# A change to a kernel

A Trainium2 kernel in raw Bass. Each change is traced through the code before it is run; then its result is given, and at the end why.

## The inputs

From the reference program:

~~~python
D_MODEL = 1024
BATCH = 1
SEQ = 512
DEPTH = 1
CONV_DIM = 1024
CONV_KERNEL = 31
CONV_PAD = (CONV_KERNEL - 1) // 2
N_HEADS = 16
N_KV_HEADS = 4
HEAD_DIM = 64
ATTN_DIM = N_HEADS * HEAD_DIM
KV_DIM = N_KV_HEADS * HEAD_DIM
WINDOW = 128
BLOCK = 128
NEG_INF = -1e30
N_BRANCH = 2
IN_DIM = 2 * CONV_DIM + ATTN_DIM + 2 * KV_DIM + N_BRANCH * D_MODEL
PEER_HEADS = 8
PEER_KEY_DIM = 256
PEER_HALF = PEER_KEY_DIM // 2
N_KEYS = 128
N_EXPERTS = N_KEYS * N_KEYS
PEER_TOPK = 16
TOKEN_CHUNK = 128
EPS = 1e-6
MEM_LEN = 256
RMS_EPS = 1e-6
RW_HEADS = 8
RW_HEAD_DIM = 64
RW_WIDTH = RW_HEADS * RW_HEAD_DIM
DECAY_LORA = 64
AAA_LORA = 64
LNX_EPS = 64e-5
L2_EPS = 1e-12
SW_HEADS = 8
SW_KV_HEADS = 2
SW_GROUP = SW_HEADS // SW_KV_HEADS
SW_HEAD_DIM = 64
SW_WIDTH = SW_HEADS * SW_HEAD_DIM
SW_KV_WIDTH = SW_KV_HEADS * SW_HEAD_DIM
ROPE_THETA = 10000.0
NEG_INF_2 = -1e30
X_HEADS = 4
X_HEAD_DIM = 128
X_WIDTH = X_HEADS * X_HEAD_DIM
N_BRANCHES = 3
IN_WIDTH = sum(IN_SPLITS)
def setup_inputs(seed=0):
    out = dict(first_inputs(seed))
    for name, value in second_inputs(seed + 1).items():
        if name != "x":
            out[name + "_2"] = value
    return out
def setup_inputs(seed=0):
    import zlib
    import numpy as np
    out = dict(_drawn_inputs(seed))
    spreads = {}
    factors = {'norm1_g': 3.339,
     'conv_ln_g': 3.606,
     'conv_ln_b': 3.997,
     'attn_sink': 40.536,
     'norm2_g': 2.754,
     'mem_norm_g_2': 8.0,
     'w2_2': 4.456,
     'a0_2': 3.966,
     'k_k_2': 15.091,
     'k_a_2': 3.148,
     'lnx_g_2': 10.707,
     'lnx_b_2': 49.207,
     'q_norm_g_2': 23.892,
     'k_norm_g_2': 23.555,
     'sinks_2': 200.0,
     'xq_norm_g_2': 8.0,
     'xk_norm_g_2': 8.0}
    for name, (base, spread) in spreads.items():
        noise = np.random.default_rng([zlib.crc32(name.encode()), seed]).standard_normal(out[name].shape)
        drawn = base * np.exp(spread * noise) if base else spread * noise
        out[name] = __import__('jax').numpy.asarray(drawn.astype(out[name].dtype))
    for name, factor in factors.items():
        out[name] = (out[name] * factor).astype(out[name].dtype)
    return out
~~~

## The kernel

This version passes the check below. Parts that the changes do not touch are left out, as marked.

~~~python
from contextlib import ExitStack
from itertools import zip_longest
import numpy as np
import concourse.bass as bass
from concourse import mybir
F32 = mybir.dt.float32
F32R = mybir.dt.float32r
U32 = mybir.dt.uint32
I32 = mybir.dt.int32
ALU = mybir.AluOpType
ACT = mybir.ActivationFunctionType
AXX = mybir.AxisListType.X
P = 128
T = 512
TT = T // P
D = 1024
# ... lines 17 to 20 left out
RING = 4
# ... lines 22 to 24 left out
PH, TOPK, NKEYS = 8, 16, 128
# ... lines 26 to 43 left out
    at = 0
    for n, count in UNITS:
# ... lines 46 to 51 left out
    at, out = 0, {}
# ... lines 53 to 58 left out
        self.tensor, (self.at, self.width) = tensor, offsets(widths)
# ... lines 60 to 67 left out
        self.eng, self.sem, self.count = eng, sem, 0
# ... lines 69 to 92 left out
    nc.tensor.matmul(to, left[0], right[0], start=start, stop=False)
    nc.tensor.matmul(to, left[0], right[1], start=False, stop=False)
    return nc.tensor.matmul(to, left[1], right[0], start=False, stop=stop)
# ... lines 96 to 101 left out
        self.arrived = [ctx.enter_context(nc.semaphore(f"weights_arrived{s}")) for s in range(RING)]
# ... lines 103 to 145 left out
    def wait(self, pe, u, i=0):
# ... lines 147 to 153 left out
        self.stage = st.sb("stage", [P, 2, T])
        self.step = self.taken = self.sent = self.early = self.before = 0
# ... lines 156 to 162 left out
        for _ in range(min(steps, DT * self.limit - self.step)):
# ... lines 164 to 195 left out
        self.marks, self.before = [], self.done
# ... lines 197 to 202 left out
        def _(pe):
            fill.pe(pe, DT * FILL2)
        @block.scalar
        def _(act):
            fill.act(act, fill.done)
        @block.sync
        def _(sp):
            fill.sp(sp)
            fill.wait_stored(sp)
        @block.gpsimd
        def _(pool):
            fill.w.low_parts(pool)
# ... lines 215 to 219 left out
class Stage:
# ... lines 221 to 234 left out
    def sb(self, name, shape, dt=F32):
        return self.ctx.enter_context(self.nc.sbuf_tensor(f"{self.name}_{name}", shape, dt))
    def sem(self, name):
        self.sems.append(self.nc.alloc_semaphore(name=f"{self.name}_{name}", num=Stage.free.pop(0)))
        return self.sems[-1]
    def block(self):
        return self.nc.Block()
def norm_to_T(nc, w, bank, name, x, tiles, gain, ident, xT, prefetch, scaled=None, row_gain=None, fill=None,
              steps=0):
# ... lines 244 to 246 left out
        at = f % per_bank * width
# ... lines 248 to 251 left out
        junk = st.sb("junk", [P, D])
# ... lines 253 to 303 left out
            def _(sp):
                if fill is None:
                    w.load(sp, prefetch)
                else:
                    fill.sp(sp)
            @block.gpsimd
            def _(pool):
                if fill is not None:
                    w.low_parts(pool)
def attention(nc, bank, name, units, *, scale, sink, ident, out, group, dim,
              fill, fill_steps, out_low=None):
    B = 4
# ... lines 316 to 318 left out
    with Stage(nc, name) as st:
# ... lines 320 to 322 left out
        diag = st.sb("diag", [P, B, P])
        top = st.sb("top", [P, B])
# ... lines 325 to 329 left out
        scores_ready, biased, top_ready = st.sem("scores_ready"), st.sem("biased"), st.sem("top_ready")
        negtop_ready, exp_ready, full_ready = st.sem("negtop_ready"), st.sem("exp_ready"), st.sem("full_ready")
        recip_ready, diag_ready, turned = st.sem("recip_ready"), st.sem("diag_ready"), st.sem("turned")
# ... lines 333 to 335 left out
        with st.block() as block:
# ... lines 337 to 377 left out
            def _(dve):
# ... lines 379 to 418 left out
                def keep(g):
                    dve.wait_ge(out_ready, group * (g + 1))
                    src = bank[4 + g % 2][:].rearrange("p (a t) -> p a t", t=P)[:, 0:group // per]
# ... lines 422 to 427 left out
                for i in range(n + 6):
                    rows = [maximum(i)] if i < n else []
# ... lines 430 to 436 left out
            def _(act):
                def exps(i):
# ... lines 439 to 446 left out
                    nc.scalar.activation(prob[:, b, 0:k], logit[:, b, 0:k] if has_bias else bank[i % 2][:, 0:k], ACT.Exp,
                                         bias=negtop[:, b:b + 1], scale=scale,
                                         accum_out=total[:, b:b + 1]).then_inc(exp_ready, 1)
                def keep(i):
# ... lines 451 to 454 left out
                    nc.scalar.activation(probT[:, i % 2, 0:k], bank[2 + i % 2][:, 0:k], ACT.Copy).then_inc(turned_kept, 1)
# ... lines 456 to 464 left out
            def _(sp):
                fill.sp(sp)
            @block.gpsimd
            def _(pool):
                fill.w.low_parts(pool)
def turn_tiles(nc, w, bank, name, pairs, ident, prefetch):
    with Stage(nc, name) as st:
        turned, kept = st.sem("turned"), st.sem("kept")
        with st.block() as block:
            @block.sync
            def _(sp):
                w.load(sp, prefetch)
            @block.tensor
            def _(pe):
                for n, (sources, _) in enumerate(pairs):
                    if n >= 6:
                        pe.wait_ge(kept, n - 5)
                    for j, s in enumerate(sources):
                        mm = nc.tensor.transpose(bank[n % 6][:, j * P:(j + 1) * P], s, ident)
                    mm.then_inc(turned, 1)
            @block.scalar
            def _(act):
                for n, (sources, to) in enumerate(pairs):
                    act.wait_ge(turned, n + 1)
                    if n:
                        act.wait_ge(kept, n)
                    src = bank[n % 6][:, 0:len(sources) * P]
# ... lines 492 to 498 stand in the diff
        z_store = nc.dram_tensor("z1_store", (FILL1, P, T), F32, kind="Internal").ap()
        with ExitStack() as inner:
            conv = split_tensor(nc, inner, "convT", [P, DT, T])
            convT = conv.whole
            qkvT = inner.enter_context(nc.sbuf_tensor("qkvT", [P, 12, T], F32))
            hT = split_tensor(nc, inner, "hT", [P, DT, T])
# ... lines 505 to 530 left out
            at = lambda g: (slice(None), slice(4 * (g % 2), 4 * (g % 2) + 4), slice((g // 2) * P, (g // 2 + 1) * P))
# ... lines 532 to 536 left out
        with ExitStack() as inner:
            mergedT = split_tensor(nc, inner, "mergedT", [P, DT, T])
            merge_first(nc, w, bank, z_store, attnT, mergedT)
            out_residual(nc, w, bank, "wout1", mergedT, x, first_unit("query") + RING, 0.5)
# ... lines 541 to 554 stand in the diff
def scale_sinks(nc, name, to, sink):
    with Stage(nc, name) as st, st.block() as block:
        @block.vector
        def _(dve):
            nc.vector.tensor_scalar(to[:], sink, float(HD ** 0.5), None, ALU.mult)
def project_first(nc, w, bank, cols, hT, qkvT, convT, fill):
    with Stage(nc, "z1") as st:
# ... lines 562 to 564 left out
        u0 = first_unit("z1")
        u_zero, gated, tap_done = st.sem("u_zero"), st.sem("gated"), st.sem("tap_done")
        with st.block() as block:
            @block.tensor
            def _(pe):
                def four_tiles(i):
                    for j in range(RING):
                        ring = w.wait(pe, u0 + j, i)
# ... lines 573 to 607 left out
            def _(sp):
                w.load(sp, first_unit("fill1") + RING)
                fill.sp(sp)
            @block.gpsimd
            def _(pool):
                nc.gpsimd.memset(u[:, :, 0:PAD], 0.0).then_inc(u_zero, 1)
                nc.gpsimd.memset(u[:, :, T + PAD:T + 2 * PAD], 0.0).then_inc(u_zero, 1)
                w.low_parts(pool)
# ... lines 616 to 685 left out
            def _(sp):
                fill.sp(sp)
            @block.gpsimd
            def _(pool):
                fill.w.low_parts(pool)
# ... lines 691 to 697 left out
        part = st.sb("part", [P, 2, 2, T])
        z_arrived = [st.sem(f"z_arrived{i}") for i in range(3)]
        conv_gated, gated, merged, high_ready = (st.sem(n) for n in ("conv_gated", "gated", "merged", "high_ready"))
        u0 = first_unit("wo")
# ... lines 702 to 722 left out
            def _(act):
                for n in range(DT):
                    w.finished(act, u0 + n)
            @block.gpsimd
            def _(pool):
                w.low_parts(pool)
# ... lines 729 to 745 left out
def out_residual(nc, w, bank, name, mergedT, x, prefetch, scale, store=None):
    with Stage(nc, name) as st:
        ready, added, stored = st.sem("ready"), st.sem("added"), st.sem("stored")
        u0 = first_unit(name)
        with st.block() as block:
            @block.sync
            def _(sp):
                w.load(sp, prefetch)
                if store is not None:
                    for t in range(TT):
                        sp.wait_ge(added, 2 * t + 2)
                        sp.dma_start(store[t * P:(t + 1) * P, :], x[:, t]).then_inc(stored, 16)
                    sp.wait_ge(stored, 16 * TT)
            @block.tensor
            def _(pe):
                for k in range(DT):
                    ring = w.wait(pe, u0 + k)
# ... lines 763 to 770 left out
            def _(act):
                for k in range(DT):
                    w.finished(act, u0 + k)
            @block.gpsimd
            def _(pool):
                w.low_parts(pool)
            @block.vector
            def _(dve):
                for n in range(2 * TT):
                    t, e = n // 2, n % 2
                    if n < 2 * TT - 1:
                        dve.wait_ge(ready, n + 1)
                    else:
# ... lines 784 to 799 stand in the diff
                    for j in range(RING):
                        ring = w.wait(pe, u0 + j, i)
                        if not first:
                            pe.wait_ge(query_kept, i * RING + (j - RING + 1))
                        for k in range(DT):
                            mm = product(nc, bank[j][:], ring[:, k], h2T[:, k], k == 0, k == DT - 1)
                        mm.then_inc(w.done, 1)
                    for j in range(RING):
                        pe.wait_ge(query_kept, i * RING + (j + 1))
                        if not first:
                            pe.wait_ge(score_kept, i * RING + (j - RING + 1))
# ... lines 811 to 816 left out
            def _(act):
                def four_tiles(i, first):
                    for j in range(RING):
# ... lines 820 to 822 left out
                        nc.scalar.activation(queryT[:, j], bank[j][:], ACT.Copy).then_inc(query_kept, 1)
                rounds(act, 3, four_tiles)
                four_tiles(3, False)
            @block.gpsimd
            def _(pool):
# ... lines 828 to 1019 stand in the diff
        ss, ms, rms, rstd = (st.sb(n, [P, TT]) for n in ("ss", "ms", "rms", "rstd"))
        squared, mean_ready, root_ready = st.sem("squared"), st.sem("mean_ready"), st.sem("root_ready")
        rstd_ready, normed = st.sem("rstd_ready"), st.sem("normed")
        with st.block() as block:
            @block.scalar
            def _(act):
                for t in range(TT):
                    if t:
                        act.wait_ge(squared, t)
                    nc.scalar.activation(junk[:], x[:, t], ACT.Square, accum_out=ss[:, t:t + 1]).then_inc(squared, 1)
                act.wait_ge(mean_ready, 1)
                nc.scalar.activation(rms[:], ms[:], ACT.Sqrt).then_inc(root_ready, 1)
            @block.vector
            def _(dve):
                dve.wait_ge(squared, TT)
                nc.vector.tensor_scalar(ms[:], ss[:], 1.0 / D, EPS, ALU.mult, ALU.add).then_inc(mean_ready, 1)
# ... lines 1036 to 1041 left out
def project_tiles(nc, w, bank, name, unit, count, src, takers, prefetch, loads=()):
    width = src.width
    with Stage(nc, name) as st:
        kept, loaded = st.sem("kept"), st.sem("loaded")
        u0 = first_unit(unit)
        with st.block() as block:
            @block.sync
            def _(sp):
                for to, of in loads:
                    sp.dma_start(to, of).then_inc(loaded, 16)
                w.load(sp, prefetch)
                if loads:
                    sp.wait_ge(loaded, 16 * len(loads))
            @block.tensor
            def _(pe):
                def four_tiles(i, first, count=RING):
                    for j in range(count):
                        ring = w.wait(pe, u0 + j, i)
# ... lines 1060 to 1077 left out
            def _(pool):
                w.low_parts(pool)
# ... lines 1080 to 1082 left out
        mm = nc.tensor.matmul(to[:, t * n:(t + 1) * n], tile[:, t * P:(t + 1) * P], selector, start=True, stop=True)
# ... lines 1084 to 1091 left out
def rms_over_partitions(nc, bank, name, tiles, gains, selector, ident, fill, steps):
    width, n = tiles[0].shape[-1], selector.shape[-1]
    columns = width // P * n
    with Stage(nc, name) as st:
        sq = st.sb("sq", [P, len(tiles), width])
        ms, root, rstd = (st.sb(k, [P, len(tiles) * columns]) for k in ("ms", "root", "rstd"))
        squared, summed, mean_ready, root_ready, rstd_ready, spread_ready, normed = (st.sem(k) for k in (
# ... lines 1099 to 1133 left out
            def _(sp):
                fill.sp(sp)
            @block.gpsimd
            def _(pool):
                fill.w.low_parts(pool)
def second_block(nc, ctx, w, bank, a, x, out, dump, load):
    cols_sb = ctx.enter_context(nc.sbuf_tensor("cols2", [P, sum(COLS2.values())], F32))
    const_sb = ctx.enter_context(nc.sbuf_tensor("const2", [P, sum(CONST2.values())], F32))
    cols, const = Columns(cols_sb, COLS2), Columns(const_sb, CONST2)
    ident = const.whole("ident")
# ... lines 1144 to 1150 left out
    st = ctx.enter_context(Stage(nc, "fill2"))
# ... lines 1152 to 1172 left out
        arrived, done = st.sem("arrived"), st.sem("done")
        @block.tensor
        def _(pe):
            fill.pe(pe, steps)
        @block.scalar
        def _(act):
            fill.begin(act)
            act.wait_ge(arrived, 16)
            for k in range(silu, n):
                nc.scalar.activation(z[:, k], z[:, k], ACT.Silu).then_inc(done, 1)
            fill.act(act)
        @block.sync
        def _(sp):
            assert fill.sent >= first + n
            fill.wait_stored(sp)
            sp.dma_start(z, fill.store[first:first + n].rearrange("n p t -> p n t")).then_inc(arrived, 16)
            fill.sp(sp)
        @block.gpsimd
        def _(pool):
            fill.w.low_parts(pool)
def memory_branch(nc, w, bank, a, cols, const, y, dump, load, fill):
    ident, ones = const.whole("ident"), const.whole("ones")
# ... lines 1195 to 1226 left out
        def _(dve):
            nc.vector.tensor_tensor(to[:], to[:], by, ALU.mult)
def sliding_branch(nc, w, bank, a, cols, const, y, dump, load, fill):
    ident = const.whole("ident")
# ... lines 1231 to 1241 left out
            def _(dve):
                nc.vector.tensor_scalar(sink8[:], cols.whole("sinks"), float(HD ** 0.5), None, ALU.mult)
# ... lines 1244 to 1264 left out
        pos = st.sb("pos", [P, T], I32)
        angle, turns, count, part, trig = (st.sb(n, [P, T]) for n in ("angle", "turns", "count", "part", "trig"))
# ... lines 1267 to 1269 left out
        step_done, reduced, trig_ready, swapped, taken = (st.sem(n) for n in (
            "step_done", "reduced", "trig_ready", "swapped", "taken"))
# ... lines 1272 to 1298 left out
            def _(pe):
                for i in range(5):
                    nc.tensor.matmul(bank[i][:], const.whole("swap"), z[:, i], start=True, stop=True).then_inc(swapped, 1)
                fill.pe(pe, 18)
            @block.scalar
            def _(act):
                fill.begin(act)
                for n, to in enumerate((sin, cos)):
                    act.wait_ge(reduced, n + 1)
                    nc.scalar.activation(to[:], trig[:], ACT.Sin).then_inc(trig_ready, 1)
                fill.act(act)
            @block.sync
            def _(sp):
                fill.sp(sp)
            @block.gpsimd
            def _(pool):
                fill.w.low_parts(pool)
def rwkv_branch(nc, w, bank, a, cols, const, hT, y, dump, load, fill):
    ident, halves = const.whole("ident"), const.whole("halves")
    with ExitStack() as s:
        sb = lambda n, shape: s.enter_context(nc.sbuf_tensor(f"rw_{n}", shape, F32))
# ... lines 1320 to 1323 left out
        B = sb("B", [P, 4, T])
# ... lines 1325 to 1339 left out
        S = sb("S", [P, T // CH + 1, 4, CH])
# ... lines 1341 to 1352 left out
        zero, step_done, mixed, tanh_ready = st.sem("zero"), st.sem("step_done"), st.sem("mixed"), st.sem("tanh_ready")
# ... lines 1354 to 1398 left out
            def _(sp):
                fill.sp(sp)
            @block.gpsimd
            def _(pool):
                fill.w.low_parts(pool)
# ... lines 1404 to 1428 left out
            def _(sp):
                fill.sp(sp)
            @block.gpsimd
            def _(pool):
                fill.w.low_parts(pool)
# ... lines 1434 to 1489 left out
            def _(sp):
                fill.sp(sp)
            @block.gpsimd
            def _(pool):
                fill.w.low_parts(pool)
def head(o):
    half, c = o // 4, o % 4
    return slice(half * HD, (half + 1) * HD), c, slice((2 * c + half) * HD, (2 * c + half + 1) * HD)
# ... lines 1498 to 1502 left out
    ident = const.whole("ident")
# ... lines 1504 to 1506 left out
        Tm, TmT, G = (st.sb(n, [P, 8, P]) for n in ("T", "TT", "G"))
        E, QA = (y[:, 2 * n:2 * n + 2].rearrange("p a (b c) -> p (a b) c", c=P) for n in range(2))
        step_done, products, turned, g_kept, filled = (st.sem(n) for n in (
            "step_done", "products", "turned", "g_kept", "filled"))
# ... lines 1511 to 1558 left out
            def _(sp):
                fill.sp(sp)
            @block.gpsimd
            def _(pool):
                fill.w.low_parts(pool)
        g_ready, d_ready, added, masked = (st.sem(n) for n in ("g_ready", "d_ready", "added", "masked"))
# ... lines 1565 to 1618 left out
            def _(sp):
                fill.sp(sp)
            @block.gpsimd
            def _(pool):
                fill.w.low_parts(pool)
# ... lines 1624 to 1649 left out
            def _(sp):
                fill.sp(sp)
            @block.gpsimd
            def _(pool):
                fill.w.low_parts(pool)
# ... lines 1655 to 1716 left out
            def _(act):
                fill.begin(act)
                fill.act(act)
            @block.sync
            def _(sp):
                fill.sp(sp)
            @block.gpsimd
            def _(pool):
                fill.w.low_parts(pool)
# ... lines 1726 to 1775 left out
            def _(act):
                fill.begin(act)
                act.wait_ge(y_ready, 1)
                nc.scalar.activation(y[:, :, here], bank[4][:].rearrange("p (c t) -> p c t", c=4), ACT.Copy
                                     ).then_inc(y_kept, 1)
                fill.act(act)
            @block.sync
            def _(sp):
                fill.sp(sp)
            @block.gpsimd
            def _(pool):
                fill.w.low_parts(pool)
# ... lines 1788 to 1793 left out
        step_done, summed, centred, squared, var_ready, root_ready = (st.sem(n) for n in (
            "step_done", "summed", "centred", "squared", "var_ready", "root_ready"))
# ... lines 1796 to 1840 left out
            def _(sp):
                fill.sp(sp)
            @block.gpsimd
            def _(pool):
                fill.w.low_parts(pool)
    dump("ya", y)
def merge_second(nc, w, bank, yT, y_low, z_store, mergedT):
    u0, g0 = first_unit("merge"), FILL2 - 24
# ... lines 1849 to 1854 left out
        part = st.sb("part", [P, 2, 2, T])
# ... lines 1856 to 1893 left out
            def _(pool):
                w.low_parts(pool)
# ... lines 1896 to 1921 left out
def program(nc, a, out, dump_to=None):
    dumped = []
    with ExitStack() as ctx:
        bank = [ctx.enter_context(nc.psum_tensor(f"bank{i}", [P, 512], F32)) for i in range(8)]
        w = Weights(nc, ctx, a["weights"])
        x = ctx.enter_context(nc.sbuf_tensor("x", [P, TT, D], F32))
        def dump(name, tensor):
# ... lines 1929 to 1933 left out
                def _(sp):
                    sp.dma_start(dump_to[name], tensor[:]).then_inc(s, 16)
                    sp.wait_ge(s, 16)
        def load(name, pairs):
            with Stage(nc, name) as st, st.block() as block:
                s = st.sem("arrived")
                @block.sync
                def _(sp):
                    for to, of in pairs:
                        sp.dma_start(to, of).then_inc(s, 16)
                    sp.wait_ge(s, 16 * len(pairs))
        with ExitStack() as one:
            cols_sb = one.enter_context(nc.sbuf_tensor("cols1", [P, sum(COLS1.values())], F32))
            const_sb = one.enter_context(nc.sbuf_tensor("const1", [P, sum(CONST1.values())], F32))
            rows = one.enter_context(nc.sbuf_tensor("rows1", [P, 2 * D], F32))
            subkeys = one.enter_context(nc.sbuf_tensor("subkeys", [P, 2, NKEYS], F32))
# ... lines 1950 to 1956 stand in the diff
    ident = np.eye(P)
    r, s3 = np.arange(P)[:, None], np.arange(3 * P)[None, :]
    dist = np.abs(r + P - s3).astype(np.float64)
    dist[dist > P] = FAR
    iota = np.broadcast_to(np.tile(np.arange(TOPK), TOPK), (P, TOPK * TOPK))
    const1 = np.concatenate([ident, np.ones((P, P)), dist, iota], 1).astype(np.float32)
# ... lines 1963 to 1983 left out
def lay_out(i):
    i = {k: np.asarray(v) for k, v in i.items()}
    col = lambda v: v.reshape(-1, P).T
# ... lines 1987 to 2001 left out
    at = np.cumsum([0, 512, 512, 512, 64, 64, 512, 512, 128, 128, 512, 512, 512, 3072])
# ... lines 2003 to 2024 left out
    cols1 = np.concatenate([col(i["norm1_g"][0]), col(i["conv_dw_w"][0]), col(i["conv_dw_b"][0]),
                            col(i["conv_ln_g"][0]), col(i["conv_ln_b"][0]), rep(i["attn_sink"][0])], 1)
    cols2 = np.concatenate([
        col(i["norm_g_2"][0]), col(i["mem_norm_g_2"][0]), col(i["mu_rkv_2"][0]), i["mu_wa_2"][0].reshape(P, 1),
        col(i["a0_2"][0]), col(i["k_k_2"][0]), col(i["k_a_2"][0]), col(i["r_k_2"][0]), col(i["lnx_g_2"][0]),
        col(i["lnx_b_2"][0]), two(i["q_norm_g_2"][0]), two(i["k_norm_g_2"][0]), i["xq_norm_g_2"][0][:, None],
# ... lines 2031 to 2037 stand in the diff
def kernel(**inputs):
    import concourse.bacc as bacc
# ... lines 2040 to 2042 left out
    a = {k: nc.dram_tensor(f"in_{k}", v.shape, mybir.dt.from_np(v.dtype), kind="ExternalInput").ap()
# ... lines 2044 to 2048 left out
~~~

## The check

Each version is built for the chip and then run in the instruction-level simulator with its race detector on. The run must end, and the outputs must be finite and agree with the reference within bounds. A version can fail by a data race, a semaphore race, a deadlock, NaN or inf, wrong values, a read of memory that it has not written, or a refusal by the build. The simulator fills memory that was never written with NaN and refuses most reads of bytes that still belong to an earlier tile.

## Change 1, to the kernel above

~~~diff
--- before.py
+++ after.py
@@ -492,7 +492,7 @@
                     if len(to.shape) == 3:
                         src = src.rearrange("p (a t) -> p a t", a=to.shape[1])
                     nc.scalar.activation(to, src, ACT.Copy).then_inc(kept, 1)
-def first_block(nc, w, bank, cols, const, rows, subkeys, peer_u, peer_v, x, dump):
+def first_block(nc, w, bank, cols, const, rows, subkeys, peer_uv, x, dump):
     ident, ones = const.whole("ident"), const.whole("ones")
     with ExitStack() as outer:
         attnT = split_tensor(nc, outer, "attnT", [P, DT, T])
@@ -541,14 +541,13 @@
     dump("x1", x)
     with ExitStack() as inner:
         h2 = inner.enter_context(nc.sbuf_tensor("h2", [P, TT, D], F32))
-        scores = inner.enter_context(nc.sbuf_tensor("scores", [P, TT, 2 * PH, NKEYS], F32))
+        score_store = nc.dram_tensor("score_store", (TT, PH, P, 2, NKEYS), F32, kind="Internal").ap()
         with ExitStack() as s:
             h2T = split_tensor(nc, s, "h2T", [P, DT, T])
             norm_to_T(nc, w, bank, "norm2", x, TT, None, ident, h2T, first_unit("query") + RING, scaled=h2,
                       row_gain=rows[:, 0:D])
-            query_scores(nc, w, bank, h2T, subkeys, scores)
-        dump("scores", scores)
-        experts(nc, w, bank, const, ident, scores, h2, peer_u, peer_v, x)
+            query_scores(nc, w, bank, h2T, subkeys, score_store)
+        experts(nc, w, bank, const, ident, score_store, h2, peer_uv, x)
     dump("x2", x)
     final_norm(nc, w, x, rows[:, D:2 * D])
     dump("y", x)
@@ -784,16 +783,26 @@
                         dve.wait_ge(w.done, u0 + DT)
                     part = x[:, t, e * 512:(e + 1) * 512]
                     nc.vector.scalar_tensor_tensor(part, bank[n][:], scale, part, ALU.mult, ALU.add).then_inc(added, 1)
-def query_scores(nc, w, bank, h2T, subkeys, scores):
+def query_scores(nc, w, bank, h2T, subkeys, score_store):
     with Stage(nc, "query") as st:
         queryT = st.sb("queryT", [P, RING, T])
+        stage = st.sb("stage", [P, RING, T])
         query_kept = st.sem("query_kept")
         u0 = first_unit("query")
         scored, score_kept = st.sem("scored"), st.sem("score_kept")
+        score_stored = [st.sem(f"score_stored{j}") for j in range(RING)]
         with st.block() as block:
             @block.sync
             def _(sp):
+                for n in range(2 * PH):
+                    w.load(sp, u0 + RING + n + 1)
+                    sp.wait_ge(score_kept, n + 1)
+                    sp.dma_start(score_store[:, n // 2, :, n % 2, :].rearrange("t p k -> p t k"),
+                                 stage[:, n % RING].rearrange("p (t k) -> p t k", t=TT)
+                                 ).then_inc(score_stored[n % RING], 16)
                 w.load(sp, first_unit("rwkv") + RING)
+                for j in range(RING):
+                    sp.wait_ge(score_stored[j], 16 * (2 * PH // RING))
             @block.tensor
             def _(pe):
                 def four_tiles(i, first):
@@ -828,192 +837,254 @@
                 w.low_parts(pool, first_unit("rwkv"))
             @block.vector
             def _(dve):
-                for n in range(16):
+                for n in range(2 * PH):
                     dve.wait_ge(scored, n + 1)
-                    nc.vector.tensor_copy(scores[:, :, n], bank[4 + n % RING][:].rearrange("p (t n) -> p t n", t=TT)
-                                          ).then_inc(score_kept, 1)
+                    if n >= RING:
+                        dve.wait_ge(score_stored[n % RING], 16 * (n // RING))
+                    nc.vector.tensor_copy(stage[:, n % RING], bank[4 + n % RING][:]).then_inc(score_kept, 1)
 HEADS = TT * PH
+PAIRS = HEADS // 2
 GROUP = 4
+GROUPS = TOPK // GROUP
 def is_first(n, bound=1):
     return isinstance(n, int) and n < bound
-def head_rounds(eng, body):
-    def pair(i):
+def is_last(n, bound=1):
+    return isinstance(n, int) and n >= HEADS - bound
+def head_pairs(eng, pairs, head):
+    def both(i):
         for b in range(2):
-            body(2 * i + b, b)
-    pair(0)
-    with eng.Fori(1, HEADS // 2 - 1) as i:
-        pair(i)
-    pair(HEADS // 2 - 1)
-def experts(nc, w, bank, const, ident, scores, h2, peer_u, peer_v, x):
-    HALF = TOPK // 2
+            head(2 * i + b, b)
+    if len(pairs) == 1:
+        both(pairs[0])
+    elif len(pairs) > 1:
+        with eng.Fori(pairs[0], pairs[-1] + 1) as i:
+            both(i)
+def experts(nc, w, bank, const, ident, score_store, h2, peer_uv, x):
     with Stage(nc, "peer") as st:
-        ubuf = st.sb("ubuf", [P, 2 * GROUP, D])
-        vbuf = st.sb("vbuf", [P, TOPK, D])
-        junk = st.sb("junk", [P, D])
+        uv = st.sb("uv", [P, TOPK, 2 * D])
         sc = st.sb("sc", [P, 2, 2, NKEYS])
         index = st.sb("index", [P, 2, TOPK], I32)
         dots, gelu, weight = (st.sb(n, [P, TOPK]) for n in ("dots", "gelu", "weight"))
         diag = same_place(nc, "peer_diag", [P, TOPK, P], w.high_offset)
         best, wheref, rcf, key = (st.sb(n, [P, 2, TOPK]) for n in ("best", "wheref", "rcf", "key"))
         where, rc = (st.sb(n, [P, 2, TOPK], U32) for n in ("where", "rc"))
-        left = st.sb("left", [P, NKEYS])
+        left = st.sb("left", [P, 2, NKEYS])
         hot = st.sb("hot", [P, 2, TOPK, TOPK])
         pair, pairleft = hot[:, 0], hot[:, 1].rearrange("p a b -> p (a b)")
         top = st.sb("top", [P, TOPK])
         pos = st.sb("pos", [P, TOPK], U32)
+        zero = st.sb("zero", [P, P])
         e, s, r = st.sb("e", [P, 2, TOPK]), st.sb("s", [P, 2]), st.sb("r", [P, 2])
-        choice_open = st.sem("choice_open")
-        scores_ready, step_done, index_ready = st.sem("scores_ready"), st.sem("step_done"), st.sem("index_ready")
+        scores_arrived = [st.sem(f"scores_arrived{b}") for b in range(2)]
+        arrived = [st.sem(f"arrived{q}") for q in range(GROUPS)]
+        step_done, scores_taken, index_ready = st.sem("step_done"), st.sem("scores_taken"), st.sem("index_ready")
         shifted, exped, recip_ready, gathers_open = (st.sem(n) for n in ("shifted", "exped", "recip_ready", "gathers_open"))
-        u_arrived = [st.sem(f"u_arrived{q}") for q in range(2)]
-        v_arrived = [st.sem(f"v_arrived{q}") for q in range(2)]
         dot_done, gelu_done, weight_ready = st.sem("dot_done"), st.sem("gelu_done"), st.sem("weight_ready")
-        diag_ready, summed, added = st.sem("diag_ready"), st.sem("summed"), st.sem("added")
+        diag_ready, summed, added, zeroed = st.sem("diag_ready"), st.sem("summed"), st.sem("added"), st.sem("zeroed")
+        tile_summed, choice_open = st.sem("tile_summed"), st.sem("choice_open")
         iota = const.whole("iota").rearrange("p (a b) -> p a b", a=TOPK)
-        score_heads = scores[:].rearrange("p t (h e) k -> p (t h) e k", e=2)
-        with st.block() as block:
+        score_heads = score_store.rearrange("t h p e k -> p (t h) e k")
+        per_tile = PH // 2
+        with st.block() as block:
+            @block.sync
+            def _(sp):
+                def head(n, b):
+                    if not is_first(n, 2):
+                        sp.wait_ge(scores_taken, n - 1)
+                    sp.dma_start(sc[:, b], score_heads[:, n]).then_inc(scores_arrived[b], 16)
+                for t in range(TT):
+                    for n in range(PH * t, PH * (t + 1)):
+                        head(n, n % 2)
             @block.gpsimd
             def _(pool):
+                nc.gpsimd.memset(zero[:], 0.0).then_inc(zeroed, 1)
                 def head(n, b):
                     pool.wait_ge(index_ready, n + 1)
-                    for half in range(2):
-                        for q in (2 * half, 2 * half + 1):
-                            if not (is_first(n) and q < 2):
-                                pool.wait_ge(dot_done, TOPK * n + GROUP * (q - 1))
-                            pool.sem_inc(gathers_open, 1)
-                            for k in range(GROUP):
-                                col = index[:, b, q * GROUP + k:q * GROUP + k + 1]
-                                pool.indirect_dma_start(ubuf[:, q % 2 * GROUP + k], None, peer_u,
-                                                        bass.IndirectOffsetOnAxis(col, 0)).then_inc(u_arrived[q % 2], 16)
-                        for q in (2 * half, 2 * half + 1):
-                            if not is_first(n):
-                                pool.wait_ge(summed, 4 * n + (q - 3))
-                            pool.sem_inc(gathers_open, 1)
-                            for k in range(q * GROUP, (q + 1) * GROUP):
-                                pool.indirect_dma_start(vbuf[:, k], None, peer_v,
-                                                        bass.IndirectOffsetOnAxis(index[:, b, k:k + 1], 0)
-                                                        ).then_inc(v_arrived[half], 16)
-                head_rounds(pool, head)
+                    for q in range(GROUPS):
+                        if not is_first(n):
+                            pool.wait_ge(summed, GROUPS * n + (q - GROUPS + 1))
+                        pool.sem_inc(gathers_open, 1)
+                        for k in range(q * GROUP, (q + 1) * GROUP):
+                            pool.indirect_dma_start(uv[:, k], None, peer_uv,
+                                                    bass.IndirectOffsetOnAxis(index[:, b, k:k + 1], 0)
+                                                    ).then_inc(arrived[q], 16)
+                head_pairs(pool, [0], head)
+                head_pairs(pool, range(1, PAIRS), head)
             @block.vector
             def _(dve):
                 def choose(n, b):
-                    count = 0
-                    def do(ins):
-                        nonlocal count
-                        count += 1
+                    wide = [P, 2, TOPK, TOPK]
+                    def step(ins):
                         ins.then_inc(step_done, 1)
-                        dve.wait_ge(step_done, count)
-                    def top16(src, rest, vals, idx):
-                        do(nc.vector.max(vals[:, 0:8], src))
-                        do(nc.vector.max_index(idx[:, 0:8], vals[:, 0:8], src))
-                        do(nc.vector.match_replace(rest, vals[:, 0:8], src, -3.0e38))
-                        do(nc.vector.max(vals[:, 8:16], rest))
-                        do(nc.vector.max_index(idx[:, 8:16], vals[:, 8:16], rest))
-                    wide = [P, 2, TOPK, TOPK]
-                    dve.wait_ge(scores_ready, n + 1)
+                    def after(k):
+                        dve.wait_ge(step_done, k)
+                    dve.wait_ge(scores_arrived[b], 8 * n + (16 - 8 * b))
                     dve.sem_inc(choice_open, 1)
                     dve.sem_clear(step_done)
                     for half in range(2):
-                        top16(sc[:, b, half], left[:], best[:, half], where[:, half])
-                    do(nc.vector.tensor_tensor(pair, best[:, 0].unsqueeze(2).broadcast_to([P, TOPK, TOPK]),
-                                               best[:, 1].unsqueeze(1).broadcast_to([P, TOPK, TOPK]), ALU.add))
-                    top16(pair.rearrange("p a b -> p (a b)"), pairleft, top[:], pos[:])
-                    nc.vector.tensor_scalar(rc[:, 0], pos[:], 4, None, ALU.logical_shift_right)
-                    nc.vector.tensor_copy(wheref[:], where[:])
-                    do(nc.vector.tensor_scalar(rc[:, 1], pos[:], 15, None, ALU.bitwise_and))
-                    do(nc.vector.tensor_copy(rcf[:], rc[:]))
-                    do(nc.vector.tensor_tensor(hot[:], rcf[:].unsqueeze(3).broadcast_to(wide),
-                                               iota.unsqueeze(1).broadcast_to(wide), ALU.is_equal))
-                    do(nc.vector.tensor_tensor(hot[:], hot[:], wheref[:].unsqueeze(2).broadcast_to(wide), ALU.mult))
-                    do(nc.vector.tensor_reduce(key[:], hot[:], AXX, ALU.add))
-                    if not is_first(n, 2):
-                        for q in range(2):
-                            dve.wait_ge(u_arrived[q], 16 * HALF * n - 16 * HALF)
-                            dve.wait_ge(v_arrived[q], 16 * HALF * n - 16 * HALF)
-                        dve.wait_ge(weight_ready, n - 1)
+                        step(nc.vector.max(best[:, half, 0:8], sc[:, b, half]))
+                        yield
+                    for half in range(2):
+                        after(half + 1)
+                        step(nc.vector.max_index(where[:, half, 0:8], best[:, half, 0:8], sc[:, b, half]))
+                        yield
+                    for half in range(2):
+                        step(nc.vector.match_replace(left[:, half], best[:, half, 0:8], sc[:, b, half], -3.0e38))
+                        yield
+                    for half in range(2):
+                        after(5 + half)
+                        step(nc.vector.max(best[:, half, 8:16], left[:, half]))
+                        yield
+                    for half in range(2):
+                        after(7 + half)
+                        ins = nc.vector.max_index(where[:, half, 8:16], best[:, half, 8:16], left[:, half])
+                        step(ins)
+                        yield
+                    step(nc.vector.tensor_tensor(pair, best[:, 0].unsqueeze(2).broadcast_to([P, TOPK, TOPK]),
+                                                 best[:, 1].unsqueeze(1).broadcast_to([P, TOPK, TOPK]), ALU.add))
+                    yield
+                    pairs = pair.rearrange("p a b -> p (a b)")
+                    after(11)
+                    step(nc.vector.max(top[:, 0:8], pairs))
+                    yield
+                    nc.vector.tensor_copy(wheref[:], where[:]).then_inc(scores_taken, 1)
+                    yield
+                    after(12)
+                    step(nc.vector.max_index(pos[:, 0:8], top[:, 0:8], pairs))
+                    yield
+                    step(nc.vector.match_replace(pairleft, top[:, 0:8], pairs, -3.0e38))
+                    yield
+                    after(14)
+                    step(nc.vector.max(top[:, 8:16], pairleft))
+                    yield
+                    after(15)
+                    step(nc.vector.max_index(pos[:, 8:16], top[:, 8:16], pairleft))
+                    yield
+                    after(16)
+                    step(nc.vector.tensor_scalar(rc[:, 0], pos[:], 4, None, ALU.logical_shift_right))
+                    step(nc.vector.tensor_scalar(rc[:, 1], pos[:], 15, None, ALU.bitwise_and))
+                    yield
+                    after(18)
+                    step(nc.vector.tensor_copy(rcf[:], rc[:]))
+                    yield
+                    after(19)
+                    step(nc.vector.tensor_tensor(hot[:], rcf[:].unsqueeze(3).broadcast_to(wide),
+                                                 iota.unsqueeze(1).broadcast_to(wide), ALU.is_equal))
+                    yield
+                    after(20)
+                    dve.wait_ge(scores_taken, n + 1)
+                    step(nc.vector.tensor_tensor(hot[:], hot[:], wheref[:].unsqueeze(2).broadcast_to(wide), ALU.mult))
+                    yield
+                    after(21)
+                    step(nc.vector.tensor_reduce(key[:], hot[:], AXX, ALU.add))
+                    yield
+                def publish(n, b):
+                    dve.wait_ge(step_done, 22)
                     nc.vector.scalar_tensor_tensor(index[:, b], key[:, 0], float(NKEYS), key[:, 1], ALU.mult,
                                                    ALU.add).then_inc(index_ready, 1)
+                    if not is_first(n, 2):
+                        dve.wait_ge(weight_ready, GROUPS * (n - 1))
                     nc.vector.tensor_scalar(e[:, b], top[:], top[:, 0:1], None, ALU.subtract).then_inc(shifted, 1)
+                def divisor(n, b):
                     dve.wait_ge(exped, n + 1)
                     nc.vector.reciprocal(r[:, b:b + 1], s[:, b:b + 1]).then_inc(recip_ready, 1)
-                def add(n, t, b):
-                    dve.wait_ge(summed, 4 * n + 4)
+                def weigh(n, b, q):
+                    at = slice(q * GROUP, (q + 1) * GROUP)
+                    dve.wait_ge(gelu_done, GROUPS * n + (q + 1))
+                    if q == 0:
+                        dve.wait_ge(recip_ready, n + 1)
                     if not is_first(n):
-                        dve.wait_ge(added, 2 * n)
+                        dve.wait_ge(diag_ready, TOPK * n + (GROUP * (q + 1) - TOPK))
+                    nc.vector.scalar_tensor_tensor(weight[:, at], gelu[:, at], r[:, b:b + 1], e[:, b, at], ALU.mult,
+                                                   ALU.mult).then_inc(weight_ready, 1)
+                def add(t):
+                    dve.wait_ge(tile_summed, t + 1)
                     for c in range(2):
                         part = x[:, t, c * 512:(c + 1) * 512]
-                        nc.vector.tensor_tensor(part, bank[2 * b + c][:], part, ALU.add).then_inc(added, 1)
-                def head(n, b):
-                    t = n // PH
-                    for q in range(4):
-                        dve.wait_ge(u_arrived[q % 2], 16 * HALF * n + 16 * GROUP * (q // 2 + 1))
-                        if q == 0 and not is_first(n):
-                            dve.wait_ge(gelu_done, n)
-                        for k in range(GROUP):
-                            if not (is_first(n) and q + k == 0):
-                                dve.wait_ge(dot_done, TOPK * n + (GROUP * q + k))
-                            nc.vector.scalar_tensor_tensor(junk[:], ubuf[:, q % 2 * GROUP + k], 1.0, h2[:, t], ALU.mult,
-                                                           ALU.mult, accum_out=dots[:, GROUP * q + k:GROUP * q + k + 1]
-                                                           ).then_inc(dot_done, 1)
-                    dve.wait_ge(gelu_done, n + 1)
-                    dve.wait_ge(recip_ready, n + 1)
-                    if not is_first(n):
-                        dve.wait_ge(diag_ready, TOPK * n)
-                    nc.vector.scalar_tensor_tensor(weight[:], gelu[:], r[:, b:b + 1], e[:, b], ALU.mult, ALU.mult
-                                                   ).then_inc(weight_ready, 1)
-                    if not is_first(n):
-                        add(n - 1, (n - 1) // PH, 1 - b)
-                    if not (isinstance(n, int) and n + 2 >= HEADS):
-                        choose(n + 2, b)
-                choose(0, 0)
-                choose(1, 1)
-                head_rounds(dve, head)
-                add(HEADS - 1, TT - 1, 1)
-            @block.scalar
-            def _(act):
-                def copy_scores(n, b):
-                    if not is_first(n, 2):
-                        act.wait_ge(index_ready, n - 1)
-                    nc.scalar.activation(sc[:, b], score_heads[:, n], ACT.Copy).then_inc(scores_ready, 1)
+                        nc.vector.tensor_tensor(part, bank[2 * (t % 2) + c][:], part, ALU.add).then_inc(added, 1)
+                def head(n, b, t):
+                    ahead = iter(()) if is_last(n, 2) else choose(n + 2, b)
+                    for q in range(GROUPS):
+                        dve.wait_ge(arrived[q], 16 * GROUP * n + 16 * GROUP)
+                        for k in range(q * GROUP, (q + 1) * GROUP):
+                            nc.vector.scalar_tensor_tensor(uv[:, k, 0:D], uv[:, k, 0:D], 1.0, h2[:, t], ALU.mult,
+                                                           ALU.mult, accum_out=dots[:, k:k + 1]).then_inc(dot_done, 1)
+                            next(ahead, None)
+                        if q == 0 and not (is_first(n) or is_last(n)):
+                            divisor(n + 1, 1 - b)
+                        next(ahead, None)
+                        weigh(n, b, q)
+                        next(ahead, None)
+                    for _ in ahead:
+                        pass
+                    if not is_last(n, 2):
+                        publish(n + 2, b)
+                for n in range(2):
+                    for _ in choose(n, n):
+                        pass
+                    publish(n, n)
+                divisor(0, 0)
+                divisor(1, 1)
+                for t in range(TT):
+                    at = lambda n, b: head(n, b, t)
+                    head_pairs(dve, [per_tile * t], at)
+                    if t:
+                        add(t - 1)
+                    if t < TT - 1:
+                        head_pairs(dve, range(per_tile * t + 1, per_tile * (t + 1)), at)
+                    else:
+                        head_pairs(dve, range(per_tile * t + 1, PAIRS - 1), at)
+                        head_pairs(dve, [PAIRS - 1], at)
+                add(TT - 1)
+            @block.scalar
+            def _(act):
                 def exps(n, b):
                     act.wait_ge(shifted, n + 1)
                     if not is_first(n, 2):
                         act.wait_ge(recip_ready, n - 1)
                     nc.scalar.activation(e[:, b], e[:, b], ACT.Exp, accum_out=s[:, b:b + 1]).then_inc(exped, 1)
                 def head(n, b):
-                    if not (isinstance(n, int) and n + 2 >= HEADS):
-                        copy_scores(n + 2, b)
-                    act.wait_ge(dot_done, TOPK * n + TOPK)
-                    if not is_first(n):
-                        act.wait_ge(weight_ready, n)
-                    nc.scalar.activation(gelu[:], dots[:], ACT.Gelu).then_inc(gelu_done, 1)
-                    act.wait_ge(weight_ready, n + 1)
-                    for k in range(TOPK):
-                        if not is_first(n) and k % GROUP == 0:
-                            act.wait_ge(summed, 4 * n + (k // GROUP - 3))
-                        nc.scalar.activation(diag[:, k], ident, ACT.Copy, scale=weight[:, k:k + 1]).then_inc(diag_ready, 1)
-                    if not (isinstance(n, int) and n + 2 >= HEADS):
-                        exps(n + 2, b)
-                copy_scores(0, 0)
-                copy_scores(1, 1)
+                    if not (is_first(n) or is_last(n)):
+                        exps(n + 1, 1 - b)
+                    for q in range(GROUPS):
+                        at = slice(q * GROUP, (q + 1) * GROUP)
+                        act.wait_ge(dot_done, TOPK * n + GROUP * (q + 1))
+                        if not is_first(n):
+                            act.wait_ge(weight_ready, GROUPS * n + (q - GROUPS + 1))
+                        nc.scalar.activation(gelu[:, at], dots[:, at], ACT.Gelu).then_inc(gelu_done, 1)
+                        act.wait_ge(weight_ready, GROUPS * n + (q + 1))
+                        if not is_first(n):
+                            act.wait_ge(summed, GROUPS * n + (q - GROUPS + 1))
+                        for k in range(q * GROUP, (q + 1) * GROUP):
+                            nc.scalar.activation(diag[:, k], ident, ACT.Copy, scale=weight[:, k:k + 1]).then_inc(diag_ready, 1)
                 exps(0, 0)
                 exps(1, 1)
-                head_rounds(act, head)
+                head_pairs(act, [0], head)
+                head_pairs(act, range(1, PAIRS - 1), head)
+                head_pairs(act, [PAIRS - 1], head)
             @block.tensor
             def _(pe):
-                def head(n, b):
-                    if not is_first(n, 2):
-                        pe.wait_ge(added, 2 * n - 2)
-                    for half in range(2):
-                        pe.wait_ge(v_arrived[half], 16 * HALF * n + 16 * HALF)
-                        for k in range(half * HALF, (half + 1) * HALF):
+                def head(n, b, t):
+                    for q in range(GROUPS):
+                        pe.wait_ge(arrived[q], 16 * GROUP * n + 16 * GROUP)
+                        for k in range(q * GROUP, (q + 1) * GROUP):
                             pe.wait_ge(diag_ready, TOPK * n + (k + 1))
                             for c in range(2):
-                                mm = nc.tensor.matmul(bank[2 * b + c][:], diag[:, k], vbuf[:, k, c * 512:(c + 1) * 512],
-                                                      start=(k == 0), stop=(k == TOPK - 1))
-                            if k % GROUP == GROUP - 1:
-                                mm.then_inc(summed, 1)
-                head_rounds(pe, head)
+                                mm = nc.tensor.matmul(bank[2 * (t % 2) + c][:], diag[:, k],
+                                                      uv[:, k, D + c * 512:D + (c + 1) * 512], start=False, stop=False)
+                        mm.then_inc(summed, 1)
+                def nothing(t, start):
+                    for c in range(2):
+                        mm = nc.tensor.matmul(bank[2 * (t % 2) + c][:], zero[:], h2[:, 0, 0:512], start=start,
+                                              stop=not start)
+                    return mm
+                pe.wait_ge(zeroed, 1)
+                for t in range(TT):
+                    if t >= 2:
+                        pe.wait_ge(added, 2 * (t - 1))
+                    nothing(t, True)
+                    head_pairs(pe, range(per_tile * t, per_tile * (t + 1)), lambda n, b: head(n, b, t))
+                    nothing(t, False).then_inc(tile_summed, 1)
 def final_norm(nc, w, x, gain):
     with Stage(nc, "final") as st:
         junk = st.sb("junk", [P, D])
@@ -1950,7 +2021,7 @@
             load("first", [(x[:], a["x"].rearrange("(t p) d -> p t d", p=P)), (cols_sb[:], a["cols1"]),
                            (const_sb[:], a["const1"]), (rows[:], a["rows1"]), (subkeys[:], a["subkeys"])])
             first_block(nc, w, bank, Columns(cols_sb, COLS1), Columns(const_sb, CONST1), rows, subkeys,
-                        a["peer_u"], a["peer_v"], x, dump)
+                        a["peer_uv"], x, dump)
         second_block(nc, ctx, w, bank, a, x, out, dump, load)
 def constants():
     p, c = np.arange(P)[:, None], np.arange(P)[None, :]
@@ -2031,7 +2102,7 @@
         i["xk_norm_g_2"][0][:, None], inv, rep(i["sinks_2"][0])], 1)
     a = dict(x=i["x"][0], weights=weights.reshape(-1, P, DT * P), cols1=cols1, cols2=cols2, const1=const1, const2=const2,
              rows1=np.concatenate([rep(i["norm2_g"][0]), rep(i["final_g"])], 1), rows2=rep(i["w0_2"][0]),
-             subkeys=i["peer_sub_keys"][0].transpose(2, 0, 1), peer_u=i["peer_u"][0], peer_v=i["peer_v"][0],
+             subkeys=i["peer_sub_keys"][0].transpose(2, 0, 1), peer_uv=np.concatenate([i["peer_u"][0], i["peer_v"][0]], 1),
              mem=i["mem_2"][0], lora=np.concatenate([i["w2_2"][0], i["a2_2"][0]], 0),
              positions=np.broadcast_to(i["positions_2"].reshape(1, T), (P, T)))
     return {k: np.ascontiguousarray(v) for k, v in a.items()}
~~~

### Trace

1. The diff, hunk by hunk.
- `first_block`: `peer_u, peer_v` become `peer_uv`. SBUF `scores` (4·16·128·4 = 32 KiB a partition) becomes DRAM `score_store` (4, 8, 128, 2, 128).
- `query_scores`: adds `stage` (8 KiB) and four `score_stored` semaphores. SP loads units one at a time and stores each score tile; DVE copies banks 4-7 into `stage`.
- `experts`: `ubuf`, `vbuf` and `junk` become `uv` [P,16,2048]. SP fetches `sc`, `arrived[q]` replaces `u_arrived`/`v_arrived`, and `choose` becomes a generator. Gelu, weight and diag go by groups of four. PSUM accumulates over a whole tile in banks 0-3, opened and closed by `zero` matmuls.
- `program`, `lay_out`: the tables are concatenated along axis 1.

2. Space. Before in the expert stage: 32 (`scores`) + 32 + 64 + 4 = 132 KiB. After: 128 for `uv`, plus 0.5 more in `left` and 0.5 for `zero`, 129 KiB. The query stage loses 32 and gains 8. Both shrink.

3. Can SP's new order in the query block starve PE? Trip n=0 loads through unit u0+4, which needs slot 0 freed, then waits `score_kept` 1. Units u0..u0+3 were prefetched by the `wout1` stage, so PE can finish round 0's products and score its first tile. Trips 0-3 load units 4-7, all that PE multiplies in round 1. Trip 4 asks for unit 8, whose slot is freed by unit 4 in round 1. The last trip reaches u0+20. The body of `w.load` is left out; nothing printed makes single-unit calls differ from one long call.

4. `stage` reuse: DVE at n=4 waits `score_stored[0]` ≥ 16, at n=15 `score_stored[3]` ≥ 48. The next DMA on a slot needs the following `score_kept`, so two DMAs never share one semaphore in flight. SP closes with each at 64, so DRAM is complete before the next block. PE's reuse of banks 4-7 still rests on `score_kept`.

5. DRAM layout. Tile n goes to h = n//2, e = n%2 and is read as `"t h p e k -> p (t h) e k"`. Stride of t is 8 times that of h, so they merge. Each read gives [P,2,128], matching `sc[:, b]`, and every element was written.

6. `sc` handoff. The DVE wait is `8 * n + (16 - 8 * b)`: n=0 gives 16, n=1 gives 16, n=2 gives 32, n=31 gives 256 = 16·16. SP loads n after `scores_taken` ≥ n−1, which is choice n−2's increment. That copy follows `after(11)`, and the last reads of `sc` are steps 5 and 6. Closed.

7. Step numbers in `choose`: max 1,2; index 3,4; replace 5,6; max 7,8; index 9,10; pair 11; max 12; index 13; replace 14; max 15; index 16; rc 17,18; rcf 19; equal 20; mult 21; reduce 22. The Trainium skill says that DRAIN does not make a Vector read-after-write safe, so each needs a wait. Index 3 waits 1, max 7 waits 5, index 9 waits 7. Pair reads `best` whole, with 8 already waited. `wheref` reads `where` (9,10) after `after(11)`. `rc` waits 16, `rcf` waits 18. Mult waits 20 and `scores_taken` n+1, covering `wheref`. `publish` waits 22 before reading `key` and `top`.

8. Overwrites there: `hot` at 20 destroys `pair` and `pairleft`, last read at 14 and 16; `after(16)` covers both. `sem_clear(step_done)` follows the previous choice's wait for 22, and every step has arrived by then. Only DVE uses that semaphore.

9. Does the generator finish? It yields 22 times; one head calls `next` 16+4+4 = 24 times, and `for _ in ahead` drains any rest. Its instructions interleave with dots that touch only `uv`, `h2`, `dots`.

10. The removed `dot_done` waits in DVE protected `junk`. Now each dot writes its own `uv[:, k, 0:D]` in place and its own column of `dots`. PE reads only `uv[:, k, D...]`, disjoint bytes.

11. Gather reuse: pool for head n, group q waits `summed` ≥ 4n+q−3: n=1,q=0 gives 2... corrected in step 12.

12. Correction: 4·1+0−3 = 1, group 0 of head 0. For n=31,q=3 it is 124, the last group of head 30. Is the DVE half also free? `summed` needs `diag_ready`, which needs `weight_ready`, then `gelu_done`, then `dot_done` ≥ 16n+4(q+1). The chain covers DVE's writes.

13. `arrived[q]`: four gathers share it, but waits ask 64(n+1), the full count. The next four start only after PE used the group. The skill's warning about shared DMA counts concerns partial totals; none is waited on.

14. `index[:, b]` lost its explicit waits. `publish(n+2)` comes after head n has waited all four `arrived[q]` for 64(n+1), so gathers of head n have read it.

15. Small buffers. `dots` of head n+1: `weigh(n, b, q)` waited `gelu_done` 4n+q+1 for each group. `gelu`: ACT waits `weight_ready` 4n+q−3. `weight`: DVE waits `diag_ready` 16n+4(q+1)−16, for n=1,q=0 4. `diag`: ACT waits `summed` 4n+q−3. `e[:, b]`: publish m waits `weight_ready` 4(m−1), all of head m−2.

16. `exps` and `divisor`. ACT head n runs `exps(n+1)`, needing `shifted` n+2, published at the end of DVE head n−1, and `recip_ready` n, from head n−2. DVE's `divisor(n+1)` in head n needs `exped` n+2, reached once ACT finished head n−1, which needs only weights and sums already fed. Heads 0 and 1 are done ahead; head 31 skips. `r[:, 1-b]`'s old readers finished by `publish(n+1)`'s `weight_ready` 4n. No cycle.

17. Loop bounds. PAIRS=16. DVE: [0],1-3,[4],5-7,[8],9-11,[12],13-14,[15]; ACT: [0],1-14,[15]; pool and PE cover 0-15. Pairs 0 and 15, where `is_first`/`is_last` matter on DVE and ACT, are Python ints. PE has no such test.

18. PSUM accumulation. `nothing(t, True)` writes zeros over all 512 columns and 128 partitions of both banks. The skill says the first matmul of a group must set the bits afresh, and later ones without that flag accumulate; these do. `zero` is waited through `zeroed`; h2 was written by norm2, so 0·h2 is 0. Every head of tile t, eight of them, adds, as the old per-head adds did.

19. Can DVE and PE meet in one bank? `add(t)` waits `tile_summed` t+1, on the last matmul. PE at t=2 waits `added` 2, at t=3 waits 4: adds 0 and 1. Those adds run after heads 8-9 and 16-17; DVE's path to them needs PE only up to heads already allowed by tiles 1 and 2. Tile 2's PE start waits for add 0, behind head 9, which depends on tile 1 only. Ordered and live. `add(TT-1)` ends the stream.

20. Semaphores: the expert stage grows from 18 to 22 names, query from 3 to 7. The contents of `Stage.free` are left out, so this cannot be totalled. Operands are legal: pool only does an SBUF memset and gathers, PE reads SBUF, 512 fp32 columns fit one bank. Row concatenation gives u in 0:D and v in D:2D, as read.

21. Weighing. No hazard stayed open. The riskiest new access is the gather over `uv`, which also holds DVE's in-place product; it is closed by `pool.wait_ge(summed, GROUPS * n + (q - GROUPS + 1))` through the diag and dot chain. Remaining doubt lies in the unseen loader and semaphore pool. The forecast is a pass.

Verdict before the run: it passes the check (chance of passing: 85 in 100).

### Result

The version passed the check. It also gave the right result on a Trainium2 chip.

## Why change 1 passed

A near version failed with a data race:

~~~text
RaceCondition: Single-core race (core 0)
WRITE(peer_e) without proper synchronization with prior op READ(peer_e) which is DVE instruction #879, but this WRITE is only synchronized with DVE instructions through #878.
[cut]
~~~

From that version to this one (the hunks that bear on the fault; 3 others are left out):

~~~diff
--- before.py
+++ after.py
@@ -987,11 +980,10 @@
                     yield
                 def publish(n, b):
-                    dve.wait_ge(step_done, STEPS * n + 22)
+                    dve.wait_ge(step_done, 22)
                     nc.vector.scalar_tensor_tensor(index[:, b], key[:, 0], float(NKEYS), key[:, 1], ALU.mult,
                                                    ALU.add).then_inc(index_ready, 1)
+                    if not is_first(n, 2):
+                        dve.wait_ge(weight_ready, GROUPS * (n - 1))
                     nc.vector.tensor_scalar(e[:, b], top[:], top[:, 0:1], None, ALU.subtract).then_inc(shifted, 1)
-                    dve.wait_ge(shifted, n + 1)
-                    dve.wait_ge(index_ready, n + 1)
-                    dve.sem_inc(step_done, STEPS - 22)
                 def divisor(n, b):
                     dve.wait_ge(exped, n + 1)
~~~

`e` has two slots, and `publish(n + 2, b)` overwrites the slot that `weigh(n, b, q)` reads. `choose` yields 22 times, six `next` calls fall in each group, and so `tensor_reduce`, step 22, is issued after the last dot of group 3. The group-3 `weigh` comes after it. `dve.wait_ge(step_done, 22)` therefore does not cover that read.

`dve.wait_ge(weight_ready, GROUPS * (n - 1))` in `publish` covers it: with m = n + 2 it asks for 4(n + 1), every `weigh` through head n.

The near version waited only for `STEPS * n + 22` before writing `e[:, b]`. Its message fits this order: synchronised through #878, likely the reduce, with a read of `peer_e` at #879, likely the group-3 `weigh`. The writer is likely the `tensor_scalar` of `publish`; the message does not name it.

The deciding rule comes from the message: queue order on DVE does not count as an order for this write after read. The Trainium skill warns of same-engine reads after writes in its VectorE page. The near version on a chip: not run.

The trace in hindsight. The forecast was right. Step 15 decided it: "publish m waits `weight_ready` 4(m−1), all of head m−2" is the wait that the near version lacked. It did not set out that the last `weigh` follows step 22, and step 21 named the `uv` gathers as the riskiest place.

Step 11 is false: "n=1,q=0 gives 2"; the value is 4 + 0 − 4 + 1 = 1, as step 12 says. Step 3 says "The last trip reaches u0+20"; the argument is u0 + 20, but where trip 0, with argument u0 + 5, loads unit u0+4, the last unit is u0+19.

Steps 3 and 20 rested on left-out lines, the body of `w.load` and `Stage.free`; the pass settles both doubts for this version.

To carry over. When a software-pipelined choice writes a double-buffered operand on the engine that also reads it, check that the wait before the write covers the last reader, and not only a step issued before that reader.
